# A change to a kernel

A Trainium2 kernel in raw Bass. Each change is traced through the code before it is run; then its result is given, and at the end why.

## The inputs

From the reference program:

~~~python
D_MODEL = 2048
BATCH = 1
SEQ = 256
DEPTH = 1
CHUNK = 64
D_MIX = D_MODEL
NORM_EPS = 1e-6
DSA_WIDTH = D_MIX // 2
DSA_HEAD_DIM = 128
DSA_HEADS = DSA_WIDTH // DSA_HEAD_DIM
IDX_HEADS = 16
IDX_DIM = 64
TOPK_MAX = 256
ROPE_THETA = 10000.0
RWKV_WIDTH = D_MIX - DSA_WIDTH
RWKV_HEAD_DIM = 64
RWKV_HEADS = RWKV_WIDTH // RWKV_HEAD_DIM
DECAY_LORA = 64
AICL_LORA = 64
GATE_LORA = 160
GN_EPS = 64e-5
N_GROUPS = 4
EXPERTS_PER_GROUP = 4
N_EXPERTS = N_GROUPS * EXPERTS_PER_GROUP
TOP_K_IN_GROUP = 2
D_EXPERT = 512
DSA_SPLITS = (DSA_WIDTH, DSA_WIDTH, DSA_WIDTH, IDX_HEADS * IDX_DIM, IDX_DIM, IDX_HEADS)
RWKV_SPLITS = (RWKV_WIDTH, DECAY_LORA, RWKV_WIDTH, RWKV_WIDTH, AICL_LORA, GATE_LORA)
DSA_COLS = sum(DSA_SPLITS)
RWKV_COLS = sum(RWKV_SPLITS)
IN_COLS = DSA_COLS + RWKV_COLS
A_HEADS = 8
A_EXPAND = 128
A_HEAD_V = 128
A_WIDTH = A_HEADS * A_EXPAND
A_CHUNK = 16
B_GROUPS = ((128, 1), (512, 4), (2048, 16))
B_HEADS_PER_GROUP = 4
B_HEAD_DIM = 64
C_WIDTH = 768
def setup_inputs(seed=0):
    out = dict(first_inputs(seed))
    for name, value in second_inputs(seed + 1).items():
        if name != "x":
            out[name + "_2"] = value
    return out
def setup_inputs(seed=0):
    import zlib
    import numpy as np
    out = dict(_drawn_inputs(seed))
    spreads = {}
    factors = {'q_gain': 7.277,
     'k_gain': 8.0,
     'k_k': 22.336,
     'k_a': 3.0,
     'ln_x_w': 6.824,
     'ln_x_b': 26.91,
     'b_route_group': 8.0,
     'b_route_expert': 29.315,
     'rel_bias_2': 49.662,
     'mix_norm_pre_2': 5.194,
     'mix_norm_post_2': 86.251,
     'b_gate_2': 37.926,
     'hgrn_norm_w_2': 53.989,
     'conv_b_2': 64.0,
     'conv_ln_g_2': 200.0,
     'conv_ln_b_2': 200.0,
     'mlp_norm_pre_2': 21.656,
     'mlp_norm_post_2': 88.651,
     'g_ffn': 4.797}
    for name, (base, spread) in spreads.items():
        noise = np.random.default_rng([zlib.crc32(name.encode()), seed]).standard_normal(out[name].shape)
        drawn = base * np.exp(spread * noise) if base else spread * noise
        out[name] = __import__('jax').numpy.asarray(drawn.astype(out[name].dtype))
    for name, factor in factors.items():
        out[name] = (out[name] * factor).astype(out[name].dtype)
    return out
~~~

## The kernel

This version passes the check below. Parts that the changes do not touch are left out, as marked.

~~~python
from contextlib import ExitStack
import numpy as np
import concourse.bass as bass
from concourse import mybir
F32 = mybir.dt.float32
F32R = mybir.dt.float32r
U32 = mybir.dt.uint32
ALU = mybir.AluOpType
ACT = mybir.ActivationFunctionType
AX = mybir.AxisListType
P = 128
D = 2048
S = 256
T = S // P
KT = D // P
# ... lines 16 to 21 stand in the diff
AW = NH * HD
RH, RN = 16, 64
# ... lines 24 to 33 left out
SLICES = 16
GH, GK = 8, 128
# ... lines 36 to 40 left out
CT = CW // P
# ... lines 42 to 65 left out
        block = u // (2 * h) == w // (2 * h)
# ... lines 67 to 109 left out
class Steps:
    def __init__(self, engine, sem):
        self.engine, self.sem, self.n = engine, sem, 0
    def __call__(self, ins):
        self.n += 1
        ins.then_inc(self.sem, 1)
        self.engine.wait_ge(self.sem, self.n)
        return ins
class Ring:
    def __init__(self, nc, sem, buf):
        self.buf = buf
        self.full = [sem(f"slot{i}_full") for i in range(RING)]
        self.free = [sem(f"slot{i}_free") for i in range(RING)]
# ... lines 123 to 126 left out
    def load(self, sp, slot, src, k, cols=NB, view=None):
        sp.wait_ge(self.free[slot], k)
        dst = (self.buf if view is None else view)[:, slot, :, 0:cols]
        sp.dma_start(dst, src).then_inc(self.full[slot], 16)
    def first(self, sp, src, slots=RING, begin=0, view=None):
        for j in range(begin, slots):
# ... lines 133 to 144 stand in the diff
            self.load(sp, j % slots, ap, base[j % slots] + (iters - 1) * per + j // slots + 1, ap.shape[-1])
        for n in range(slots):
            self.loads[n] = base[n] + iters * per
    def done(self, engine, j, i, body, slots=RING):
        engine.wait_ge(self.free[j % slots], i * (body // slots) + (self.uses[j % slots] + j // slots + 2))
    def used(self, iters, body, slots=RING):
        for n in range(slots):
            self.uses[n] += iters * body // slots
class Split:
    HALF = KC // 2
    def __init__(self, stage, ring, act, body, ready=None, slots=RING, width=NB, view=None, align=512):
        self.view = ring.buf if view is None else view
        self.ring, self.act, self.body, self.nc = ring, act, body, stage.chip.nc
        self.ready, self.slots = ready is not None, slots
# ... lines 159 to 165 left out
    def begin_scalar(self, sc, cols=lambda j: NB):
# ... lines 167 to 171 left out
    def begin_vector(self, ve, cols=lambda j: NB):
# ... lines 173 to 179 left out
    def begin_tensor(self, pe):
        pe.sem_inc(self.half_used, 2)
# ... lines 182 to 189 left out
    def chunks(self, make, engine, i, first, last, cols=lambda j: NB):
# ... lines 191 to 196 left out
    def done(self, engine, j, i=0):
        self.ring.done(engine, j, i, self.body, self.slots)
    def half_done(self, engine, j):
        engine.wait_ge(self.half_used, j + 3)
    def hi_half(self, sc, j, half, i, cols=NB):
        ring, slot = self.ring, j % self.slots
# ... lines 203 to 210 left out
    def hi(self, sc, j, i, cols=NB):
        for half in range(2):
            self.hi_half(sc, j, half, i, cols)
    def lo_half(self, ve, j, half, i, cols=NB):
# ... lines 215 to 218 left out
    def lo(self, ve, j, i, cols=NB):
        for half in range(2):
            self.lo_half(ve, j, half, i, cols)
    def use_half(self, pe, j, half, out, parts, k0, first, last, cols=NB, tiles=T, i=0):
# ... lines 223 to 233 left out
    def use(self, pe, j, i, out, parts, k0, first, last, cols=NB, tiles=T):
# ... lines 235 to 255 left out
class Chip:
    def __init__(self, nc, ctx, dram):
# ... lines 258 to 260 left out
        self.ring = Ring(nc, lambda n: ctx.enter_context(nc.semaphore(n)),
                         ctx.enter_context(nc.sbuf_tensor("ring", [P, RING, KC, NB], F32)))
        self.cols = ctx.enter_context(nc.sbuf_tensor("cols", [P, P], F32))
        self.warm = ctx.enter_context(nc.sbuf_tensor("warm", [P, 1], F32))
    def c(self, name):
        at, n = COL[name]
        return self.const[:, at:at + n]
    def warm_root(self):
        self.nc.scalar.activation(self.warm[:], self.c("ones")[:, 0:1], ACT.Sqrt)
class Stage:
    def __init__(self, chip, name):
        self.chip, self.name, self.ctx, self.sems = chip, name, ExitStack(), []
# ... lines 273 to 280 left out
    def sb(self, name, shape, dt=F32, align=32):
        return self.ctx.enter_context(self.chip.nc.sbuf_tensor(f"{self.name}_{name}", shape, dt, align_bytes=align))
    def sem(self, name):
        self.sems.append(self.chip.nc.alloc_semaphore(f"{self.name}_{name}"))
        return self.sems[-1]
    def steps(self, engine, name):
        return Steps(engine, self.sem(name))
CC = {}
# ... lines 289 to 291 left out
    CC[_k] = (_n, _r)
    _n += _r
NPAR = _n
def load_parameters(chip, x, y, sums, zero, first_weights):
    nc, ring, d = chip.nc, chip.ring, chip.dram
    with Stage(chip, "par") as st:
        rows = st.sb("rows", [P, P])
        loaded, rows_in, turned, cleared = (st.sem(n) for n in ("loaded", "rows_in", "turned", "cleared"))
# ... lines 300 to 302 left out
            def _(sp):
                src = d["x"][0].rearrange("(t p) n -> t p n", p=P)
                for t in range(T):
                    sp.dma_start(x[:, t], src[t]).then_inc(x_in[t], 16)
                ring.first(sp, first_weights, 3, 0, ring.packed(W1, FEW))
            @block.tensor
            def _(pe):
                for slot in range(RING):
                    pe.sem_inc(ring.free[slot], 1)
                pe.wait_ge(loaded, 16)
                pe.wait_ge(rows_in, 16 * len(CC))
                nc.tensor.transpose(chip.psum[:, 0, 0:NPAR], rows[0:NPAR, :],
                                    chip.c("ident")[0:NPAR, 0:NPAR]).then_inc(turned, 1)
            @block.vector
            def _(ve):
                nc.vector.memset(zero, 0.0).then_inc(cleared, 1)
                ve.wait_ge(turned, 1)
                nc.vector.tensor_copy(chip.cols[:, 0:NPAR], chip.psum[:, 0, 0:NPAR]).then_inc(cleared, 1)
            @block.scalar
            def _(sc):
                sc.dma_start(chip.const[:], d["consts"][:, 0:MAIN]).then_inc(loaded, 16)
                for name, (at, n) in CC.items():
                    src = d[name]
                    if name == "conv_b_2" or len(src.shape) == 2:
                        src = src.rearrange("a (r p) -> (a r) p", p=P)
                    sc.dma_start(rows[at:at + n, :], src).then_inc(rows_in, 16)
                sc.wait_ge(loaded, 16)
                chip.warm_root()
                for t in range(T):
                    sc.wait_ge(x_in[t], 16)
                    nc.scalar.activation(y[:, t], x[:, t], ACT.Square, accum_out=sums[:, t])
class Normed:
    def __init__(self, chip, st, x, y, sums, out, gain, shift=None):
        self.chip, self.x, self.y, self.sums, self.out, self.gain, self.shift = chip, x, y, sums, out, gain, shift
# ... lines 337 to 345 left out
        nc, step = self.chip.nc, Steps(ve, self.dve)
# ... lines 347 to 362 left out
    def leave_scalar(self, sc, q):
        g = 2 * q
        sc.wait_ge(self.turned, g + 1)
        for k in (2 * g, 2 * g + 1):
            ins = self.chip.nc.scalar.activation(self.out[:, k], self.bank(g)[:, k % 2 * S:(k % 2 + 1) * S], ACT.Identity,
                                                 scale=self.gain[:, k:k + 1],
                                                 bias=0.0 if self.shift is None else self.shift[:, k:k + 1])
# ... lines 370 to 395 left out
class Modulation:
    def __init__(self, chip, ctx):
        nc = chip.nc
        self.chip, self.used, self.loaded, self.left, self.start = chip, 0, 0, 0, 0
        self.row = ctx.enter_context(nc.sbuf_tensor("ada_row", [P, NB], F32))
        self.copied, self.stored = (ctx.enter_context(nc.semaphore(f"ada_{n}")) for n in ("copied", "stored"))
        at = CC["c_2"][0]
        self.c = lambda k: chip.cols[:, at + k:at + k + 1].broadcast_to([P, 32])
        self.bank = lambda part: chip.psum[:, 7]
    def source(self, i, j):
# ... lines 406 to 412 stand in the diff
    def spare_tick(self, j):
        return 9 + 15 * j // 4
    def spare_sync(self, sp):
        for j in range(self.SPARE):
            yield max(0, self.spare_tick(j - 2) + 1)
            if j >= 2:
                sp.wait_ge(self.spent, j - 1)
            sp.dma_start(self.tiles[j % 2], self.source(0, j)).then_inc(self.filled[j % 2], 16)
    def spare_tensor(self, pe):
        nc = self.chip.nc
        for j in range(self.SPARE):
# ... lines 424 to 427 left out
            if k == 0 and part:
                pe.wait_ge(self.copied, part)
            pe.wait_ge(self.filled[j % 2], 16 * (j // 2 + 1))
# ... lines 431 to 433 left out
            mm.then_inc(self.spent, 1)
    def spare_scalar(self, sc):
        for part in range(self.SPARE // KT):
            yield self.spare_tick(part * KT + KT - 1) + 1
            sc.wait_ge(self.spent, part * KT + KT)
            self.row_out(sc)
    def spared(self):
        self.used = self.loaded = self.SPARE
    def begin(self):
        ring = self.chip.ring
        self.loads, self.uses, self.start = list(ring.loads), list(ring.uses), self.loaded
        self.loaded += RING
    def end(self, upto):
        ring, n = self.chip.ring, (upto - self.start) // RING
        ring.loads, ring.uses = [x + n - 1 for x in self.loads], [x + n for x in self.uses]
    def load(self, sp, upto):
        for j in range(self.loaded, upto):
            self.chip.ring.load(sp, j % RING, self.source(0, 0), self.loads[j % RING] + (j - self.start) // RING)
            self.loaded += 1
    def use(self, pe, n):
        ring, nc = self.chip.ring, self.chip.nc
# ... lines 455 to 480 left out
def row(ap):
    return ap.partition_broadcast(P).rearrange("p a n -> p (a n)")
def rwkv(chip, mixT, x1, vt, bonus, ada):
    nc, d, bank = chip.nc, chip.dram, chip.psum
# ... lines 485 to 494 left out
    with Stage(chip, "rw") as st:
        cur = st.sb("cur", [P, T, CUR])
        sig_w, rate = (st.sb(n, [P, T, AW]) for n in ("sig_w", "rate"))
        kk, gate = (x1[:, t].rearrange("p (t n) -> p t n", t=T) for t in range(T))
# ... lines 499 to 542 left out
        with nc.Block() as block:
            @block.sync
            def _(sp):
# ... lines 546 to 556 left out
                sp.dma_start(rows[:, 0], row(d["k_k"])).then_inc(rows_in, 16)
                sp.dma_start(rows[:, 1], row(d["k_a"])).then_inc(rows_in, 16)
# ... lines 559 to 563 left out
                sp.dma_start(rows[:, 2], row(d["r_k"].rearrange("a h c -> a (h c)"))).then_inc(rk_in, 16)
# ... lines 565 to 571 stand in the diff
                nc.gpsimd.memset(low[LW:LW + 1, 0:2], 1.0).then_inc(ones_in, 1)
                po.wait_ge(masks_in, 16)
                eye = over(mask("rw_ident"), 1, SLOT)
                po.wait_ge(ready, 3)
                nc.gpsimd.tensor_copy(NT.rearrange("p (m n) -> p m n", n=H), eye).then_inc(nt_set, 1)
                po.wait_ge(bonus_made, 1)
                nc.gpsimd.tensor_copy(N_.rearrange("p (m n) -> p m n", n=H), eye).then_inc(n_set, 1)
                po.wait_ge(v_in, 48)
                step(nc.gpsimd.tensor_tensor(tall(v_prev), tall(v_prev), tall(v), ALU.subtract))
                step(nc.gpsimd.tensor_tensor(tall(v_prev), tall(v_prev), over(mu_v, 1, T), ALU.mult))
                nc.gpsimd.tensor_tensor(tall(v), tall(v), tall(v_prev), ALU.add).then_inc(v_ready, 1)
            @block.vector
            def _(ve):
# ... lines 585 to 592 left out
                ve.sem_inc(mixed, 1)
                ve.wait_ge(k_in, 48)
                shift(K0, AW)
                ve.wait_ge(rows_in, 32)
# ... lines 597 to 600 left out
                ve.sem_inc(asked, 1)
# ... lines 602 to 737 left out
            def _(pe):
# ... lines 739 to 801 left out
                for f in range(8):
# ... lines 803 to 809 stand in the diff
                        for cp in range(2):
# ... lines 811 to 937 left out
ORDER_OUT = [(0, 0), (0, 1), (1, 0), (1, 1), (0, 2), (0, 3), (1, 2), (1, 3)] + [(b, c) for b in (2, 3) for c in range(KC)]
def mix_output(chip, mixT, x1, vt, bonus, ada, weights, next_weights):
    nc, d, ring, bank = chip.nc, chip.dram, chip.ring, chip.psum
    body, turns_at, spare = len(ORDER_OUT), 3, 8
# ... lines 942 to 944 left out
    sq, gate, v = tall(x1[:, 0]), tall(x1[:, 1]), tall(vt[:])
# ... lines 946 to 952 stand in the diff
        norm, stat, newton = (st.sb(n, [P, T, RH]) for n in ("norm", "stat", "newton"))
        x_in, left, rows_in, dve, centred, squared, asked, rooted, ready, turned, moved = (
            st.sem(n) for n in ("x_in", "left", "rows_in", "dve", "centred", "squared", "asked", "rooted", "ready",
                                "turned", "moved"))
        with nc.Block() as block:
            @block.sync
            def _(sp):
                sp.dma_start(lnr[:, 0], row(d["ln_x_w"])).then_inc(rows_in, 16)
                sp.dma_start(lnr[:, 1], row(d["ln_x_b"])).then_inc(rows_in, 16)
                for j in range(body):
                    b, c = ORDER_OUT[j]
                    if j == spare:
                        sp.wait_ge(turned, 4)
                        sp.dma_start(x1[:], d["x"][0].rearrange("(t p) n -> p t n", p=P)).then_inc(x_in, 16)
                    ring.load(sp, j % FEW, weights(0, b * KC + c), ring.loads[j % FEW] + j // FEW + 1)
                    if j < spare:
                        s = spare_slot(j)
                        ring.load(sp, s, ada.source(0, j), ring.loads[s] + j // FEW + 1)
                for s in range(RING):
                    ring.loads[s] += (body if s < FEW else spare) // FEW
                ada.loaded += spare
                for s in (4, 5, 6, 7, 0, 1, 2, 3):
                    ring.load(sp, s, next_weights(0, s), ring.loads[s] + 1)
                    ring.loads[s] += 1
# ... lines 977 to 1025 left out
            def _(ve):
# ... lines 1027 to 1056 left out
                nc.vector.tensor_tensor(sq, y, gate, ALU.mult).then_inc(ready, 1)
# ... lines 1058 to 1072 left out
SLOTS = AT[3] + CAP[3]
PITCH, ALIGN = 280, 64
class RouteInputs:
# ... lines 1076 to 1080 left out
    def load(self, sp):
        w, b, d = self.w, self.b, self.d
        sp.dma_start(w[:, :, 0:NG], d["w_route_group"][0].rearrange("(k p) n -> p k n", p=P)).then_inc(self.w_in, 16)
        sp.dma_start(w[:, :, NG:], d["w_route_expert"][0].rearrange("(k p) n -> p k n", p=P)).then_inc(self.w_in, 16)
        sp.dma_start(b[:, 0:NG], row(d["b_route_group"])).then_inc(self.b_in, 16)
        sp.dma_start(b[:, NG:], row(d["b_route_expert"])).then_inc(self.b_in, 16)
        sp.dma_start(self.masks[:], d["consts"][:, RT0:NCONST]).then_inc(self.masks_in, 16)
def normed_parts(chip, name, x, y, parts, gain, ada, inputs):
    nc, bank = chip.nc, chip.psum
    with Stage(chip, name) as st:
# ... lines 1091 to 1093 left out
        groups = KT // 2
        src = lambda k: bank[:, k // 2 % 4, k % 2 * S:(k % 2 + 1) * S]
        with nc.Block() as block:
# ... lines 1097 to 1103 stand in the diff
                    nc.scalar.activation(y[:, t], x[:, t], ACT.Square, accum_out=mean[:, t:t + 1]).then_inc(summed, 1)
                root(nc, mean[:], scale[:], asked, rooted)
                for g in range(groups):
                    sc.wait_ge(turned, g + 1)
                    for k in (2 * g, 2 * g + 1):
                        ins = nc.scalar.activation(parts[0][:, k], src(k), ACT.Identity, scale=gain[:, k:k + 1])
                    ins.then_inc(hi_made, 1)
            @block.vector
            def _(ve):
                step = Steps(ve, dve)
                ve.wait_ge(summed, T)
                step(nc.vector.tensor_scalar(mean[:], mean[:], 1.0 / D, 1e-6, ALU.mult, ALU.add))
                inverse_root(nc, step, mean[:], scale[:], tmp[:], asked, rooted)
                for t in range(T):
                    nc.vector.tensor_scalar(y[:, t], x[:, t], scale[:, t:t + 1], None, ALU.mult).then_inc(scaled, 1)
                for g in range(groups):
                    ve.wait_ge(hi_made, g + 1)
                    for k in (2 * g, 2 * g + 1):
                        ins = nc.vector.scalar_tensor_tensor(parts[1][:, k], src(k), gain[:, k:k + 1],
                                                             parts[0][:, k].bitcast(F32), ALU.mult, ALU.subtract)
                    ins.then_inc(lo_made, 1)
            @block.tensor
            def _(pe):
                ada.use(pe, 8)
                pe.wait_ge(scaled, T)
                for g in range(groups):
                    if g >= 4:
                        pe.wait_ge(lo_made, g - 3)
                    for q in range(2 * T):
                        k, t = 2 * g + q // T, q % T
                        mm = nc.tensor.transpose(bank[:, g % 4, q * P:(q + 1) * P], y[:, t, k * P:(k + 1) * P],
                                                 chip.c("ident"))
                    mm.then_inc(turned, 1)
class Routing:
    def __init__(self, ctx, nc):
        sb = lambda n, s, dt=F32, align=32: ctx.enter_context(nc.sbuf_tensor(f"rt_{n}", s, dt, align_bytes=align))
# ... lines 1140 to 1157 left out
def route(chip, y, rt, back, gain, ada, inputs, source):
    nc, d, bank = chip.nc, chip.dram, chip.psum
    N = NG + NE
    with Stage(chip, "route") as st:
# ... lines 1162 to 1173 left out
        slots = st.sb("slots", [P, T, SLOTS], F32R)
# ... lines 1175 to 1177 left out
        (w_hi, w_lo, made, copied, turned, dve, gone, exps, picked, counted, slotted, weighed,
         backs, gathered, hi_made, lo_made) = (
            st.sem(n) for n in ("w_hi", "w_lo", "made", "copied", "turned", "dve", "shifted",
# ... lines 1181 to 1185 left out
        spare = (5, 6, 7, 0)
        gather = lambda k: bank[:, spare[k % 4], 0:SLOTS]
        with nc.Block() as block:
            @block.sync
            def _(sp):
                sp.wait_ge(ordered, 1)
                chip.ring.first(sp, expert_chunk(sp, rt, source))
            @block.tensor
            def _(pe):
# ... lines 1195 to 1200 left out
                pe.wait_ge(copied, 1)
# ... lines 1202 to 1208 left out
                for t in range(T):
                    nc.tensor.matmul(bank[:, 2, 0:NG], chip.c("ones"), pick[:, t], start=(t == 0), stop=(t == T - 1))
                nc.tensor.matmul(bank[:, 2, NG:2 * NG], mask("rt_ahead"), pick[:, 0], start=True, stop=True)
                nc.tensor.matmul(bank[:, 2, 2 * NG:3 * NG], chip.c("ones"), pick[:, 0], start=True, stop=False)
                nc.tensor.matmul(bank[:, 2, 2 * NG:3 * NG], mask("rt_ahead"), pick[:, 1], start=False,
# ... lines 1214 to 1220 stand in the diff
                        pe.wait_ge(lo_made, k - 3)
                    for t in range(T):
                        for n, part in enumerate((y_hi, y_lo)):
                            mm = nc.tensor.matmul(gather(k), part[:, t, k * P:(k + 1) * P], slots[:, t],
# ... lines 1225 to 1245 left out
            def _(sc):
                sc.wait_ge(w_in, 32)
                nc.scalar.copy(w_parts[0][:], w[:]).then_inc(w_hi, 1)
                for t in range(T):
                    nc.scalar.copy(y_hi[:, t], y[:, t]).then_inc(y_cast, 1)
                sc.wait_ge(gone, 1)
                nc.scalar.activation(gp[:], gp[:], ACT.Exp).then_inc(exps, 1)
                sc.wait_ge(gone, 2)
                nc.scalar.activation(ep[:], ep[:], ACT.Exp).then_inc(exps, 1)
                ada.leave(sc)
                for k in range(KT):
                    sc.wait_ge(gathered, k + 1)
                    nc.scalar.activation(rt.slot_parts[0][:, k, 0:SLOTS], gather(k), ACT.Identity,
                                         scale=gain[:, k:k + 1]).then_inc(hi_made, 1)
            @block.vector
            def _(ve):
# ... lines 1262 to 1317 left out
                ve.sem_inc(slotted, 1)
# ... lines 1319 to 1334 left out
                ve.sem_inc(weighed, 1)
# ... lines 1336 to 1349 left out
def experts(chip, x1, rt, back, he, sums, ada, mod, modc, squares, source, next_weights):
    nc, ring, bank, d = chip.nc, chip.ring, chip.psum, chip.dram
    n_up, one = 8, 12
    last = len(ROUNDS) - 1
    body = len(ROUNDS) * one
    base = lambda s: n_up + s * one
    rank = lambda s: ROUNDS[s][0]
    tiles = lambda s: T if rank(s) == 0 else 1
    rows = lambda s: P if rank(s) == 0 else CAP[rank(s)]
    low = lambda s, b: (4 if b % 2 == 0 else 6) if rank(s) == 0 else 4 + b
    ends = lambda s: rank(s) > 0 and ROUNDS[s][1] == EPG - 1
# ... lines 1361 to 1367 stand in the diff
        act_done, he_done, turned, heT_hi, heT_lo, added, placed, returned = (
# ... lines 1369 to 1377 left out
        with nc.Block() as block:
# ... lines 1379 to 1387 stand in the diff
            def _(pe):
                def up(s, j0, ended=None):
                    for j in range(n_up):
                        split.use(pe, j0 + j, 0, lambda t, j=j: bank[0:rows(s), 2 * (j // KC) + t], parts(s),
                                  j % KC * KC, j % KC == 0, j % KC == KC - 1, tiles=tiles(s))
                        if ended is not None and j % 2:
                            give_back(ended, j // 2, 4)
                def down(s, j0, ended=None, behind=None):
                    pe.wait_ge(heT_lo, s + 1)
                    for b in range(4):
# ... lines 1398 to 1403 left out
                        split.use(pe, j0 + b, 0, lambda t, b=b: bank[0:rows(s), low(s, b) + t], he_parts(s), 0, True, True,
                                  tiles=tiles(s))
# ... lines 1406 to 1431 left out
                nc.tensor.transpose(bank[:, 7, 0:n_mod], mod_rows, chip.c("ident")[0:n_mod, 0:n_mod]).then_inc(mod_turned, 1)
# ... lines 1433 to 1477 left out
            def _(ve):
# ... lines 1479 to 1517 left out
                step = Steps(ve, mod_dve)
                ve.wait_ge(mod_in, 32)
                step(nc.vector.tensor_tensor(mod_rows, mod_rows, mod_bias, ALU.add))
# ... lines 1521 to 1527 stand in the diff
                    step(nc.vector.scalar_tensor_tensor(g, g, 1.0, chip.cols[:, c0:c0 + KT], ALU.add, ALU.mult))
# ... lines 1529 to 1545 left out
def feed_forward(chip, act, out, weights, per, x, squares0, gain, shift, part, post):
    nc, ring, bank, d = chip.nc, chip.ring, chip.psum, chip.dram
    flat = act[:].rearrange("p (t k) s -> p t (k s)", t=T)
    gate, bias, at_row = flat[:, 0], flat[:, 1], slice(part * D, (part + 1) * D)
# ... lines 1550 to 1552 left out
    body, last = one * per, SLICES - 1
    rounds, left = divmod(last, per)
    pair = lambda b: 4 if b % 2 == 0 else 6
# ... lines 1556 to 1562 stand in the diff
        r_dve, r_asked, r_rooted, r_summed, n_summed, cleared = (
            st.sem(n) for n in ("r_dve", "r_asked", "r_rooted", "r_summed", "n_summed", "cleared"))
        half_row = lambda h: slice(h * (D // 2), (h + 1) * (D // 2))
# ... lines 1566 to 1569 left out
        weight, squares, warm = st.sb("weight", [P, D]), st.sb("squares", [P, T, D // NB]), st.sb("warm", [P, 1])
        ss, rs, nt = (st.sb(n, [P, T]) for n in ("ss", "rs", "nt"))
        rows_in, dve, squared, asked, rooted, summed, stored = (
            st.sem(n) for n in ("rows_in", "dve", "squared", "asked", "rooted", "summed", "stored"))
        he_parts = lambda k, t: tuple(x[:, k, t * P:(t + 1) * P] for x in heT)
        final = at(rounds, left, 4, 1)
        def steps(engine, step):
            with engine.Fori(0, rounds) as i:
                for e in range(per):
                    step(i, e)
            for e in range(left):
                step(rounds, e)
# ... lines 1582 to 1593 stand in the diff
                        sp.wait_ge(summed, 2 * t + n + 1)
                        sp.dma_start(to[t][:, cols], x[:, t, cols]).then_inc(stored, 16)
                sp.wait_ge(stored, 16 * 2 * T)
            @block.tensor
            def _(pe):
# ... lines 1599 to 1616 left out
                def step(i, e):
                    up(i, base(e))
                    down(i, e, base(e) + n_up)
                    pe.wait_ge(added, at(i, e, 4, 4))
                    turn_he(i, e)
                split.begin_tensor(pe)
                norm.tensor(pe)
# ... lines 1624 to 1635 stand in the diff
                    sc.wait_ge(turned, at(i, e, 1, 1))
# ... lines 1637 to 1639 left out
                def step(i, e):
                    turned_hi(i, e)
                    hi(i, base(e), 2, 6)
                    f(i, e, base(e) + 3)
                    hi(i, base(e), 6, one + 2)
# ... lines 1645 to 1671 left out
            def _(ve):
# ... lines 1673 to 1676 left out
                def turned_lo(i, e):
                    ve.wait_ge(heT_hi, at(i, e, 1, 1))
                    for k in range(2):
                        ks = slice(2 * k, 2 * k + 2)
                        ins = nc.vector.tensor_tensor(heT[1][:, ks], bank[:, 4 + k].rearrange("p (k s) -> p k s", k=2),
# ... lines 1682 to 1688 stand in the diff
                                            ALU.add).then_inc(added, 1)
                def step(i, e):
                    turned_lo(i, e)
                    lo(i, base(e), 2, n_up + 2)
                    f(i, e)
                    for b in range(4):
                        lo(i, base(e), n_up + 2 + b, n_up + 3 + b)
                        add(i, e, b, base(e) + n_up + b)
                ve.sem_inc(he_done, 1)
# ... lines 1698 to 1715 left out
                ve.wait_ge(cleared, 4)
# ... lines 1717 to 1731 stand in the diff
                        ve.wait_ge(squared, T * b)
                        vstep(nc.vector.tensor_tensor(out[:, :, done], out[:, :, done], over(gate[:, done], 1, T), ALU.mult))
                ve.wait_ge(added, final + 4)
                vstep(nc.vector.tensor_tensor(he[:], out[:, :, rest_], over(gate[:, rest_], 1, T), ALU.mult))
                ve.wait_ge(squared, T * 4)
                vstep(nc.vector.tensor_reduce(ss[:], squares[:], AX.X, ALU.add))
                vstep(nc.vector.tensor_scalar(ss[:], ss[:], 1.0 / D, 1e-6, ALU.mult, ALU.add))
                inverse_root(nc, vstep, ss[:], rs[:], nt[:], asked, rooted)
                for t in range(T):
# ... lines 1741 to 1747 stand in the diff
    mm.then_inc(turned, 1)
BLOCKS = [12, 13, 14, 15] + list(range(12))
GATES = 3 * D // NB
class Ticks:
# ... lines 1752 to 1758 left out
    def rest(self):
        while any(due is not None for _, due in self.parts):
            self()
class Rooms:
    def __init__(self, chip, st):
        self.slots = chip.ring.buf[:, FEW:].rearrange("p s k n -> p (s k n)")
        self.work = None
        self.tab, self.most, self.total = st.sb("tab", [BUCKETS + 1, BH]), st.sb("most", [P, 2, 1]), st.sb("total", [P, 2, 1])
# ... lines 1767 to 1772 left out
class BiasRows:
    def __init__(self, chip, st, rooms):
        self.chip = chip
# ... lines 1776 to 1779 left out
        self.tab_in, self.dve, self.wide, self.made, self.vecs, self.stored = (
            st.sem(n) for n in ("tab_in", "tab_dve", "wide", "bias_made", "vecs", "rows_out"))
    def sync(self, sp):
# ... lines 1783 to 1786 left out
        for h in range(0, BH, 4):
            yield 9 + h
            sp.wait_ge(self.vecs, h + 4)
            sp.dma_start(d["bias_rows"][h:h + 4].rearrange("h p n -> p h n"), self.vec[:, h:h + 4]).then_inc(self.stored, 16)
# ... lines 1791 to 1800 left out
        nc, step = self.chip.nc, Steps(ve, self.dve)
# ... lines 1802 to 1811 left out
class Convolution:
# ... lines 1813 to 1815 left out
        self.chip, self.start, self.stored = chip, start, stored
# ... lines 1817 to 1828 left out
        self.end = start + self.TAPS + 2 * CK
# ... lines 1830 to 1840 left out
        chip, nc, bank = self.chip, self.chip.nc, self.chip.psum
# ... lines 1842 to 1857 left out
                mm = nc.tensor.matmul(bank[:, 7, n * S:n * S + S], chip.c("ones"), (self.acc, self.sq)[n][:, c],
                                      start=(c == 0), stop=(c == CT - 1))
            mm.then_inc(self.summed, 1)
    def scalar(self, sc):
        nc, bank = self.chip.nc, self.chip.psum
# ... lines 1863 to 1873 left out
        for c in range(CT):
            nc.scalar.activation(self.acc[:, c], self.acc[:, c], ACT.Silu, scale=self.col("conv_ln_g_2")[:, c:c + 1],
                                 bias=self.col("conv_ln_b_2")[:, c:c + 1]).then_inc(self.finished, 1)
    def vector(self, ve):
        nc, bank, acc, step = self.chip.nc, self.chip.psum, self.acc, Steps(ve, self.dve)
# ... lines 1879 to 1885 left out
        n, done = step.n, CT // 2
# ... lines 1887 to 1902 left out
        step.n = n
# ... lines 1904 to 1923 left out
        self.chip, self.yT, self.start, self.stored = chip, yT, start, stored
# ... lines 1925 to 1947 left out
        self.after = start + self.FIRST + self.EACH * self.LEVELS
# ... lines 1949 to 1971 left out
        nc, bank = self.chip.nc, self.chip.psum
        for g, (src, _) in enumerate(self.turns):
# ... lines 1974 to 2014 left out
        nc, bank, step = self.chip.nc, self.chip.psum, Steps(sc, self.act)
# ... lines 2016 to 2023 left out
        for g, (_, dst) in enumerate(self.turns):
# ... lines 2025 to 2029 left out
        step(nc.scalar.activation(self.kT, self.z, ACT.Sigmoid, scale=-1.0))
# ... lines 2031 to 2033 left out
        step(nc.scalar.activation(self.qh, self.qh, ACT.Exp, scale=-1.0))
        yield self.start + 13
        sc.wait_ge(self.asked_e, 2)
        step(nc.scalar.activation(self.la, self.la, ACT.Ln, scale=2.0 ** 50))
        step(nc.scalar.activation(self.l1, self.l1, ACT.Ln))
        step(nc.scalar.activation(self.qh, self.qh, ACT.Ln, bias=1.0))
# ... lines 2040 to 2044 left out
        step(nc.scalar.activation(self.suf, self.suf, ACT.Exp, scale=-1.0))
        yield self.start + 19
        step(nc.scalar.activation(self.suf, self.suf, ACT.Ln, bias=1.0))
# ... lines 2048 to 2065 left out
        nc, bank, step = self.chip.nc, self.chip.psum, Steps(ve, self.dve)
# ... lines 2067 to 2161 left out
        self.chip, self.yT, self.start, self.stored = chip, yT, start, stored
# ... lines 2163 to 2168 left out
        self.bias = [tiled(rooms.flat(W, BH * P), P), tiled(rooms.slot(2, 0, BH * S), S)]
        self.probT = tiled(rooms.slot(2, BH * S, n3 * T * P), P)
        self.most, self.total = rooms.most, rooms.total
# ... lines 2172 to 2194 left out
        chip, nc, bank, n3 = self.chip, self.chip.nc, self.chip.psum, len(GROUPS)
# ... lines 2196 to 2198 left out
        for g, (src, _) in enumerate(self.turns):
# ... lines 2200 to 2244 left out
        nc, bank, n3 = self.chip.nc, self.chip.psum, len(GROUPS)
        for g, (_, dst) in enumerate(self.turns):
# ... lines 2247 to 2270 left out
        nc, bank, n3, step = self.chip.nc, self.chip.psum, len(GROUPS), Steps(ve, self.dve)
# ... lines 2272 to 2297 left out
        self.chip, self.yT, self.post = chip, yT, post
# ... lines 2299 to 2301 left out
        self.gate = [[tiled(rooms.slot(0, (3 * n + b) * one, one), NB) for b in range(3)] for n in range(2)]
        self.row, self.bias, self.weight = (rooms.slot(0, at, D) for at in (6 * one, 0, 3 * one))
# ... lines 2304 to 2308 left out
            st.sem(f"mg_{n}") for n in ("used", "taken", "dve", "turned", "m_hi", "m_lo", "row_in", "rows_in", "row_made",
                                        "squared", "left"))
# ... lines 2311 to 2316 left out
    nc, ring, d, bank = chip.nc, chip.ring, chip.dram, chip.psum
    n_in = len(BLOCKS)
    body = (WO0 + ROUNDS2) * KC
    cols = lambda j: W2 if j < n_in * KC else NB
# ... lines 2321 to 2324 left out
        split = Split(st, ring, yT, body, slots=FEW)
# ... lines 2326 to 2947 left out
            def _(pe):
                tick = Ticks(da.tensor(pe), ada.spare_tensor(pe))
                split.begin_tensor(pe)
                norm.tensor(pe)
                for j in range(body):
                    n, c = divmod(j, KC)
                    for half in range(2):
                        if c == half == 0 and n >= 2:
                            pe.wait_ge(evicted, n - 1)
                        if n == 0 and half == 0:
                            pe.wait_ge(split.act_lo, c + 1)
                        split.use_half(pe, j, half, lambda t: bank[:, pair(n).start + t, 0:W1], split.parts, c * KC,
                                       c == half == 0, c == KC - 1 and half == 1, W1)
                        tick()
                tick.rest()
# ... lines 2963 to 2990 left out
            def _(ve):
                tick = Ticks(da.vector(ve))
                norm.factors(ve)
                for q in range(KC):
                    norm.scale(q)
                norm.parts_lo(ve, split, lambda: split.lo(ve, 0, 0, W1), lambda: split.lo(ve, 1, 0, W1))
                for j in range(body):
                    for half in range(2):
                        if j + 2 < body:
                            split.lo_half(ve, j + 2, half, 0, W1)
                        tick()
                tick.rest()
        ring.used(1, body, FEW)
        ada.spared()
def load_order(d):
    win, wout = weight_blocks(d["w_in"][0], W1), weight_blocks(d["w_out"][0], NB)
    gate = d["w_e_gate"][0].rearrange("e (c k p) n -> e c p k n", p=P, k=KC)
# ... lines 3008 to 3040 left out
def program(nc, d):
    src = load_order(d)
    with ExitStack() as ctx:
# ... lines 3044 to 3047 left out
        with Stage(chip, "pro") as st:
            pool, qkT, sums0 = st.sb("pool", [P, 2 * T * D]), st.sb("qkT", [P, 2 * NH * S]), st.sb("sums", [P, T, 1])
            tiles = lambda n: pool[:, n * T * D:(n + 1) * T * D].rearrange("p (t n) -> p t n", t=T)
            load_parameters(chip, tiles(0), tiles(1), sums0, qkT[0:1, 0:RW_COLS], src["win"])
            first_stream(chip, pool, sums0[:], qkT, actT, gain("g_mix"), src["win"], d["proj1"], 1, ada)
        x1 = ctx.enter_context(nc.sbuf_tensor("x1", [P, T, D], F32))
# ... lines 3054 to 3058 left out
        modc = ctx.enter_context(nc.sbuf_tensor("modc", [P, 6 * KT], F32))
        squares = ctx.enter_context(nc.sbuf_tensor("squares", [P, T, D // NB], F32))
        with ExitStack() as moe:
            rt = Routing(moe, nc)
            y = actT[:].rearrange("p (t k) s -> p t (k s)", t=T)
            with Stage(chip, "rin") as rin:
                inputs = RouteInputs(chip, rin)
# ... lines 3066 to 3072 stand in the diff
            part = lambda j: modc[:, j * KT:(j + 1) * KT]
            squares2 = second.enter_context(nc.sbuf_tensor("squares2", [P, T, D // NB], F32))
            second_mixers(chip, x1, actT, part(1), part(0), squares, squares2, src["stream"], src["mlp"])
            h2T = second.enter_context(nc.sbuf_tensor("h2T", [P, KT, S], F32))
# ... lines 3077 to 3085 left out
def declare(nc, arrays):
    d = {n: nc.dram_tensor(f"in_{n}", a.shape, F32, kind="ExternalInput").ap() for n, a in arrays.items()}
    d["out"] = nc.dram_tensor("out_x", (1, S, D), F32, kind="ExternalOutput").ap()
    d["mod"] = nc.dram_tensor("mod", (2, 6 * D), F32, kind="Internal").ap()
# ... lines 3090 to 3110 left out
~~~

## The check

Each version is built for the chip and then run in the instruction-level simulator with its race detector on. The run must end, and the outputs must be finite and agree with the reference within bounds. A version can fail by a data race, a semaphore race, a deadlock, NaN or inf, wrong values, a read of memory that it has not written, or a refusal by the build. The simulator fills memory that was never written with NaN and refuses most reads of bytes that still belong to an earlier tile.

## Change 1, to the kernel above

~~~diff
--- before.py
+++ after.py
@@ -16,6 +16,7 @@
 RING = 8
 FEW = 4
 KC = 4
+KT_HALF = KT // 2
 NB = 512
 HD, NH = 128, 8
 IH, ID = 16, 64
@@ -133,12 +134,13 @@
             ap = src(0, j)
             self.load(sp, j, ap, self.loads[j] + 1, ap.shape[-1], view)
             self.loads[j] += 1
-    def rest(self, sp, src, iters, body, slots=RING):
+    def rest(self, sp, src, iters, body, slots=RING, beside=lambda i, j: None):
         per, base = body // slots, [n - 1 for n in self.loads]
         if iters > 1:
             with sp.Fori(0, iters - 1) as i:
                 for j in range(slots, body + slots):
                     ap = src(i, j) if j < body else src(i + 1, j - body)
+                    beside(i, j - slots)
                     self.load(sp, j % slots, ap, i * per + (base[j % slots] + j // slots + 1), ap.shape[-1])
         for j in range(slots, body):
             ap = src(iters - 1, j)
@@ -406,7 +408,7 @@
         part, k = divmod(self.loaded + j, KT)
         w = self.chip.dram["w_ada_2"][0]
         return w[k * P:(k + 1) * P, part * D:(part + 1) * D].rearrange("p (b n) -> p b n", n=NB)
-    SPARE = 48
+    SPARE = 32
     def spares(self, st, tiles, conditioned):
         self.tiles, self.conditioned = tiles, conditioned
         self.filled, self.spent = [st.sem(f"filled{n}") for n in range(2)], st.sem("spent")
@@ -565,7 +567,7 @@
                 sp.dma_start(masks[:], d["consts"][:, RW0:HG0]).then_inc(masks_in, 16)
                 chip.ring.first(sp, ada.source)
                 ada.begin()
-                ada.load(sp, 72)
+                ada.load(sp, 56)
             @block.gpsimd
             def _(po):
                 step = Steps(po, pool_dve)
@@ -803,7 +805,7 @@
                     t, qh, kind = f // 4, f // 2 % 2, f % 2
                     if f == 3:
                         ada.use(pe, 4)
-                        pe.wait_ge(ada.copied, 4)
+                        pe.wait_ge(ada.copied, 3)
                     if f >= 4:
                         pe.wait_ge(masked, f - 3)
                     for q in range(4 * qh, 4 * qh + 4):
@@ -946,7 +948,7 @@
     pair = lambda b: slice((b % 2) * T, (b % 2) * T + T)
     last = lambda b: max(j for j, at in enumerate(ORDER_OUT) if at[0] == b)
     spare_slot = lambda n: FEW + n % FEW
-    ada.end(72)
+    ada.end(56)
     with Stage(chip, "wout") as st:
         split = Split(st, ring, mixT, body, slots=FEW)
         lnr = st.sb("lnr", [P, 2, AW])
@@ -1097,7 +1099,7 @@
             @block.sync
             def _(sp):
                 inputs.load(sp)
-                ada.load(sp, 96)
+                ada.load(sp, 80)
             @block.scalar
             def _(sc):
                 for t in range(T):
@@ -1214,7 +1216,7 @@
                                  stop=True).then_inc(counted, 1)
                 ada.use(pe, 5)
                 pe.wait_ge(slotted, 1)
-                pe.wait_ge(ada.copied, 6)
+                pe.wait_ge(ada.copied, 5)
                 pe.wait_ge(y_left, T)
                 def gather_in(k):
                     if k >= 4:
@@ -1361,7 +1363,7 @@
     with Stage(chip, "moe") as st:
         split = Split(st, ring, None, body, ready=rt.parts, align=ALIGN)
         heT = [st.sb(f"heT_{n}", [P, KC, S], F32R, ALIGN) for n in ("hi", "lo")]
-        n_mod = 6 * KT
+        n_mod = 5 * KT
         mod_rows, mod_bias = (mod[0:n_mod, n * P:(n + 1) * P] for n in range(2))
         mod_in, mod_dve, mod_turned, mod_made, squared = (
             st.sem(n) for n in ("mod_in", "mod_dve", "mod_turned", "mod_made", "squared"))
@@ -1379,9 +1381,9 @@
             @block.sync
             def _(sp):
                 chunk = expert_chunk(sp, rt, source)
-                sp.wait_ge(ada.stored, 16 * 6)
-                sp.dma_start(mod_rows, d["mod"][0:1].rearrange("a (r p) -> (a r) p", p=P)).then_inc(mod_in, 16)
-                sp.dma_start(mod_bias, d["b_ada_2"].rearrange("a (r p) -> (a r) p", p=P)).then_inc(mod_in, 16)
+                sp.wait_ge(ada.stored, 16 * 5)
+                sp.dma_start(mod_rows, d["mod"][0:1, 0:5 * D].rearrange("a (r p) -> (a r) p", p=P)).then_inc(mod_in, 16)
+                sp.dma_start(mod_bias, d["b_ada_2"][:, 0:5 * D].rearrange("a (r p) -> (a r) p", p=P)).then_inc(mod_in, 16)
                 ring.rest(sp, chunk, 1, body)
                 ring.first(sp, next_weights, FEW)
             @block.tensor
@@ -1521,7 +1523,7 @@
                 lo(0, n_up, n_up + 2)
                 f(0)
                 ve.wait_ge(mod_turned, 1)
-                step(nc.vector.tensor_copy(modc[:], bank[:, 7, 0:n_mod]))
+                step(nc.vector.tensor_copy(modc[:, 0:n_mod], bank[:, 7, 0:n_mod]))
                 ve.sem_inc(mod_made, 1)
                 for part, name in ((1, "mix_norm_pre_2"), (4, "mlp_norm_pre_2")):
                     g, c0 = modc[:, part * KT:(part + 1) * KT], CC[name][0]
@@ -1556,7 +1558,11 @@
     base = lambda e: n_up + e * one
     at = lambda i, e, step, first: i * (per * step) + (e * step + first)
     with Stage(chip, "mlp") as st:
-        split = Split(st, ring, act, body)
+        split = Split(st, ring, act, body, slots=FEW)
+        spare = ring.buf[:, FEW:].rearrange("p s k n -> p s (k n)")
+        tiles, total = (spare[:, 0], spare[:, 1]), spare[:, 2]
+        w_part = d["w_ada_2"][0][:, at_row].rearrange("(k p) n -> k p n", p=P)
+        filled, spent, pool, row_made = [st.sem(f"filled{n}") for n in range(2)], st.sem("spent"), st.sem("pool"), st.sem("row_made")
         n_sums = st.sb("n_sums", [P, T, 2])
         norm = Normed(chip, st, x, out, n_sums[:], act, gain, shift)
         r_ss, r_rs, r_nt = (st.sb(n, [P, T]) for n in ("r_ss", "r_rs", "r_nt"))
@@ -1582,12 +1588,17 @@
         with nc.Block() as block:
             @block.sync
             def _(sp):
-                ring.first(sp, weights, RING, FEW)
+                for n in range(2):
+                    sp.dma_start(tiles[n], w_part[n]).then_inc(filled[n], 16)
+                def beside(i, j):
+                    if j % KT in (5, 13):
+                        e = j % KT // KT_HALF
+                        sp.wait_ge(spent, i * 2 + (e + 1))
+                        sp.dma_start(tiles[e], w_part[bass.ds(i * 2 + (e + 2), 1)].rearrange("k p n -> (k p) n")).then_inc(filled[e], 16)
                 sp.wait_ge(split.act_lo, KT // KC)
-                sp.dma_start(gate, row(d["mod"][0:1, at_row])).then_inc(rows_in, 16)
                 sp.dma_start(bias, row(d["b_ada_2"][:, at_row])).then_inc(rows_in, 16)
                 sp.dma_start(weight[:], row(d[post])).then_inc(rows_in, 16)
-                ring.rest(sp, weights, SLICES // per, body)
+                ring.rest(sp, weights, SLICES // per, body, FEW, beside)
                 to = d["out"][0].rearrange("(t p) n -> t p n", p=P)
                 for t in range(T):
                     for n, cols in enumerate((head, rest_)):
@@ -1624,12 +1635,31 @@
                 up(0, 0)
                 turn_he(0, -1)
                 steps(pe, step)
+                pe.wait_ge(spent, KT)
+                for b in range(4):
+                    mm = nc.tensor.matmul(bank[:, b], chip.c("ones"), total[:, b * NB:(b + 1) * NB], start=True, stop=True)
+                mm.then_inc(row_made, 1)
                 down(rounds, left, base(left))
+            @block.gpsimd
+            def _(po):
+                step = Steps(po, pool)
+                c0 = CC["c_2"][0]
+                for k in range(KT):
+                    c, x = chip.cols[:, c0 + k:c0 + k + 1], tiles[k % 2]
+                    po.wait_ge(filled[k % 2], 16 * (k // 2 + 1))
+                    for b in range(4):
+                        n = slice(b * NB, (b + 1) * NB)
+                        if k == 0:
+                            step(nc.gpsimd.tensor_scalar(total[:, n], x[:, n], c, None, ALU.mult))
+                        else:
+                            step(nc.gpsimd.tensor_scalar(x[:, n], x[:, n], c, None, ALU.mult))
+                            step(nc.gpsimd.tensor_tensor(total[:, n], total[:, n], x[:, n], ALU.add))
+                    po.sem_inc(spent, 1)
             @block.scalar
             def _(sc):
                 hi = lambda i, j0, first, end: split.chunks(split.hi, sc, i, j0 + first, j0 + end)
                 def f(i, e, j):
-                    ring.done(sc, j, i, body)
+                    ring.done(sc, j, i, body, FEW)
                     sc.wait_ge(he_done, at(i, e, 1, 2))
                     nc.scalar.activation(act_[:], bank[:, 0:2], ACT.Relu).then_inc(act_done, 1)
                 def turned_hi(i, e):
@@ -1682,7 +1712,7 @@
                                                       heT[0][:, ks].bitcast(F32), ALU.subtract)
                     ins.then_inc(heT_lo, 1)
                 def add(i, e, b, j):
-                    ring.done(ve, j, i, body)
+                    ring.done(ve, j, i, body, FEW)
                     ve.wait_ge(added, at(i, e, 4, b + 1))
                     cols = slice(b * NB, (b + 1) * NB)
                     nc.vector.tensor_tensor(out[:, :, cols], out[:, :, cols], bank[:, pair(b):pair(b) + 2],
@@ -1717,15 +1747,17 @@
                 ve.sem_inc(added, 1)
                 f(0, -1)
                 vstep = Steps(ve, dve)
-                ve.wait_ge(rows_in, 48)
-                vstep(nc.vector.tensor_tensor(gate, gate, bias, ALU.add))
-                vstep(nc.vector.tensor_tensor(gate, gate, weight[:], ALU.mult))
                 steps(ve, step)
                 turned_lo(rounds, left)
+                ve.wait_ge(rows_in, 32)
+                ve.wait_ge(row_made, 1)
                 for b in range(4):
                     cols = slice(b * NB, (b + 1) * NB)
                     if b < 2:
                         lo(rounds, base(left), 2 + b, 3 + b)
+                    at_b = slice(b * NB, (b + 1) * NB)
+                    vstep(nc.vector.tensor_tensor(gate[:, at_b], bank[:, b], bias[:, at_b], ALU.add))
+                    vstep(nc.vector.tensor_tensor(gate[:, at_b], gate[:, at_b], weight[:, at_b], ALU.mult))
                     add(rounds, left, b, base(left) + b)
                     if b:
                         done = slice((b - 1) * NB, b * NB)
@@ -1741,7 +1773,7 @@
                     for cols, y in ((head, out[:, t, head]), (rest_, he[:, t])):
                         nc.vector.scalar_tensor_tensor(x[:, t, cols], y, rs[:, t:t + 1], x[:, t, cols], ALU.mult,
                                                        ALU.add).then_inc(summed, 1)
-        ring.used(SLICES // per, body)
+        ring.used(SLICES // per, body, FEW)
 def turn(nc, pe, bank, ident, src, turned):
     for q, x in enumerate(src):
         mm = nc.tensor.transpose(bank[:, q * P:(q + 1) * P], x, ident)
@@ -3066,7 +3098,7 @@
                 normed_parts(chip, "norm_ffn", x1, y, rt.parts, gain("g_ffn"), ada, inputs)
                 he, sums = y[:, 0, 0:T * FE].rearrange("p (t n) -> p t n", t=T), y[:, 1]
                 back = y[:, 0, T * FE:T * FE + (NG - 1) * S].rearrange("p (r s) -> p r s", s=S)
-                ada.end(96)
+                ada.end(80)
                 route(chip, y, rt, back, gain("g_ffn"), ada, inputs, src["moe"])
             experts(chip, x1, rt, back, he, sums, ada, y[:, 0, D - 2 * P:], modc, squares, src["moe"], src["stream"])
         with ExitStack() as second:
~~~

### Trace

Step 1. Hunks in order.
- Constant `KT_HALF = KT // 2` = 8.
- `Ring.rest` gains a callback `beside(i, j - slots)`, called only inside its Fori.
- `SPARE` 48 -> 32; `ada.load`/`ada.end` 72 -> 56 and 96 -> 80; `ada.copied` waits 4 -> 3 and 6 -> 5.
- `experts`: `n_mod` 96 -> 80, `ada.stored` 16*6 -> 16*5, `mod`/`b_ada_2` reads cut to 5*D, `modc[:, 0:n_mod]` written.
- `feed_forward`: Split, `rest`, `done`, `used` move to FEW slots; ring slots 4 to 6 become `tiles[0]`, `tiles[1]`, `total`; new semaphores `filled0/1`, `spent`, `pool`, `row_made`; a GpSimd program; four PE matmuls into banks 0 to 3; the `gate` row is formed from those banks.

Step 2. Does the Modulation accounting still meet part boundaries? Old: 48, 72, 80 after the eight spare loads of `mix_output`, 96. New: 32, 56, 64, 80. Every count moves by 16, one part, so `divmod(.., KT)` gives the same k and a part one lower. Slots agree: 48 % 8 = 32 % 8 = 0. `end(56)` has n = (56-32)//8 = 3, as (72-48)//8 was. If the later `begin` sits at 64, n for 80 is 2, as (96-80)//8 was; that `begin` is in left-out lines. `SPARE // KT` is 2, and `spared` sets both counters to 32. The two printed absolute waits on `copied` drop by one, as does `stored`. The body of `use` is left out; what is printed there shows no other constant to correct. This closes on the printed lines.

Step 3. Does anything still read part 5 of `d["mod"]` or `modc`? The old reader was `row(d["mod"][0:1, at_row])`, now removed. `mod_rows` is [80,128] from 5*2048 elements; its transpose gives [128,80] in bank 7, and the copy writes `modc[:, 0:80]`. Printed users of `modc` are parts 0 and 1 for the mixers and 1 and 4 in the loop. The final call to `feed_forward` is left out; its gain and shift must be parts 4 and 3 to have been meaningful beside gate 5. No printed line reads the unwritten columns 80 to 95.

Step 4. Does the tile stream issue all 16 tiles? `f(i, e, base(e) + 3)` puts the last up chunk at 3, so n_up is 4, and four down chunks give one = 8. `per` is passed from left-out lines; `i * 2` and the test on 5 and 13 fit per = 2, body = 16, 8 iterations, rounds = 7, left = 1. Then `beside` sees j from 0 to 15, acting at 5 (e = 5//8 = 0) and 13 (e = 1).
- i = 0: wait `spent` 1, tile 2 into `tiles[0]`; wait 2, tile 3 into `tiles[1]`.
- i = 3: waits 7 and 8, tiles 8 and 9.
- i = 6: waits 13 and 14, tiles 14 and 15.
With the two initial DMAs that is 16, and the last `bass.ds` index is 6*2+3 = 15, in bounds. Size-1 k merges with p into [128, 2048], equal to a slot's KC*NB = 2048.

Step 5. Can GpSimd read a half-landed tile, or a DMA overwrite one in use? For k = 0 it waits `filled[0]` 16; k = 2 waits 32; k = 15 waits `filled[1]` 128. Tile k+2 is not issued until `spent` reaches k+1, so each `filled` semaphore has one DMA in flight. The Trainium skill's DMA engine page warns that two DMAs in flight sharing a semaphore can fill the count early; that case does not arise. `spent` is raised by a sequencer instruction, which alone would not show completion, but every preceding operation went through `Steps`, which waits on its own completion increment. `total` is written in full at k = 0 before it is read at k = 1.

Step 6. Are the GpSimd operands legal and are their bytes free? All are fp32 in SBUF: a [128,512] tensor and a [128,1] scalar from `chip.cols`, the same `c_2` column that `Modulation.c` feeds to its matmul. Slots 4 to 7 held `Rooms` in an earlier stage. The removed `ring.first(sp, weights, RING, FEW)` shows that these slots entered this stage with no prefetched weights. No later load touches them, since Split and `rest` are on four slots. The earlier stage's end lies in left-out lines, but the old `first` wrote the same slots at the same place, there behind `free` waits. The new DMAs carry no such wait and lean on the Block's end for order with the last Rooms readers; what the Block does at its end is not printed.

Step 7. Do four slots deadlock the weight pipeline? Load j+4 needs chunk j freed. DVE runs `lo` through base+5, then `f`; base+5 needs base+1 freed, and `up` on PE frees it without needing that `f`. Later `lo` of base+9 comes before `add` 3; it needs base+5 freed, which is down b = 1, and that does not need `add` 3. Scalar reads base+5 before `f` in the same way. Initial counts: slots 0 to 3 hold chunks 0 to 3, `rest` starts at j = 4, `per` = 4, and `done` uses body//slots = 4 with the same slots. `used` adds 32 to `uses`, matching `base + 32` in `loads`. The Split formulas for `full` are left out, but take `slots`.

Step 8. Can the new waits form a cycle? PE waits `spent` 16 after `steps(pe, step)`. Tile 15 is issued at i = 6 just before chunk 17 of that window; reaching there needs chunk 12 of iteration 6 freed, long before the PE's wait. Beside the completions of its own steps, GpSimd waits only for DMA. DVE waits `row_made` after `turned_lo`, which PE produced earlier in `turn_he`. PE then needs `heT_lo`, already given. No cycle.

Step 9. Are banks 0 to 3 free at the row matmuls? `up` uses banks 0 and 1; their last reader is Relu on Scalar, and `f` on DVE follows it, which leads to `he_done`. `turn_he` transposes that `he`, so PE must have waited for it, though the wait is left out. `turned_lo` reads banks 4 and 5, and `down` uses pairs 4 and 6. DVE reads banks 0 to 3 after `row_made`, attached to the last matmul; the tensor engine page says matmuls complete in program order. Each is one bank of 512 fp32 with `start=True`. Where Scalar's squares put their elementwise result is left out, so a PSUM scratch cannot be excluded.

Step 10. Are the values right and `gate` ready in time? `ones` transposed times `total` sums over partitions into every row: the modulation row. Bias is added, then the post weight is multiplied in, as before. Block b is made before `add` b; block b-1 is used afterwards, and `rest_` after the loop. `rows_in` 32 matches two DMAs. Each DVE add has one PSUM input.

Step 11. No fault stands. The riskiest access is the reuse of slots 4 to 6 and of banks 0 to 3; within the stage, `sp.wait_ge(spent, i * 2 + (e + 1))` guards the reload of the tiles and `ve.wait_ge(row_made, 1)` guards DVE's reads of the banks. What remains is the left-out boundary and scratch. The forecast is a pass.

Verdict before the run: it passes the check (chance of passing: 85 in 100).

### Result

The version passed the check. It also gave the right result on a Trainium2 chip.

## Why change 1 passed

A near version deadlocked:

~~~text
DeadlockException: Deadlock detected!
simulate(): machine quiescent with 14 timeline(s) still parked — deadlock:
  The program has branches, so an instruction said to be still to come may never run.
  Core 0: ACT is stuck at I-24697 (RegisterAlu, just before kernel.py:1664): slot7_free (Sem115) is 32 and must be >= 33. Everything found on this core that adds to it has run; PE I-13506 (Matmult, kernel.py:233) is the last in program order.
  Core 0: PE is stuck at I-23586 (EventSemaphor
~~~

From that version to this one:

~~~diff
--- before.py
+++ after.py
@@ -1660,5 +1660,5 @@
                 hi = lambda i, j0, first, end: split.chunks(split.hi, sc, i, j0 + first, j0 + end)
                 def f(i, e, j):
-                    ring.done(sc, j, i, body)
+                    ring.done(sc, j, i, body, FEW)
                     sc.wait_ge(he_done, at(i, e, 1, 2))
                     nc.scalar.activation(act_[:], bank[:, 0:2], ACT.Relu).then_inc(act_done, 1)
@@ -1713,5 +1713,5 @@
                     ins.then_inc(heT_lo, 1)
                 def add(i, e, b, j):
-                    ring.done(ve, j, i, body)
+                    ring.done(ve, j, i, body, FEW)
                     ve.wait_ge(added, at(i, e, 4, b + 1))
                     cols = slice(b * NB, (b + 1) * NB)
~~~

Stage `mlp` now runs weights on four slots: `Split(st, ring, act, body, slots=FEW)`, with `ring.rest(..., FEW, beside)`. Slots 4 to 6 hold the row sum's tiles and total, and no weight chunk uses slots 4 to 7. So a wait counted over eight slots that lands on one of slots 4 to 7 asks for a free that nobody gives. The rule is in the code: `done` waits on `free[j % slots]` for `i * (body // slots) + (self.uses[j % slots] + j // slots + 2)`, and its default is `slots=RING`.

Here `f` and `add` pass `FEW`. With `n_up` 4 (inferred from printed ranges), the first looped `f` has j = 4 + 3 = 7. Under `FEW` that is slot 3, with threshold `uses[3]` + 3, which PE reaches after chunk 7.

The near version omitted the argument: slot 7, threshold `uses[7]` + 2. The message agrees: ACT I-24697, just before the Relu, needs `slot7_free` >= 33 and finds 32, and everything found that adds to it has run. That makes `uses[7]` 31, left from earlier stages. The first looped `add` (j = 8 to 11) would, under the default, still land on slots 0 to 3, with threshold `uses` + 3 where `FEW` asks `uses` + 4: a wait met one use of the slot (four chunks) too early, not one that parks. The message as printed does not show DVE. In the kernel before the change, eight slots were in use and the default was right.

The new tiles are guarded separately by `filled` and `spent`, the row banks by `row_made`.

The trace in hindsight. The forecast was right. Step 7 decided it: "`done` uses body//slots = 4 with the same slots". It did not run the first looped `f`, j = 7, where the default would have picked slot 7. Recounted: 2 + 14 tiles, last index 15, `filled` 128, `used` 32, `n_mod` 80. Step 3's gain and shift parts, Step 4's `per` and Step 9's square scratch and he wait rested on left-out lines; Step 6 left the stage boundary open. The clean run settles these for the simulator's schedule, and the chip result was right as well.

To carry over. When a stage is moved to fewer ring slots, find every load, use, `done` and closing count that has a slots default, and compute its slot and threshold for the first chunk index beyond the new slot count.
